# A change to a kernel

A Trainium2 kernel in Tile for eight cores. Each change is traced through the code before it is run; then its result is given, and at the end why.

## The inputs

From the reference program:

~~~python
D_MODEL = 2048
BATCH = 1
SEQ = 256
DEPTH = 1
MEM_LEN = 256
CONV_WIDTH = 1024
CONV_K = 31
SSM_WIDTH = 1024
SSM_GROUP = 16
SSM_GROUPS = SSM_WIDTH // SSM_GROUP
SSM_STATE = 64
XA_HEADS = 4
XA_HEAD_DIM = D_MODEL // XA_HEADS
D_FF = 5632
FFN_K = 3
EPS = 1e-6
DT_MIN = 1e-3
DT_MAX = 1e-1
IN_COLS = 2 * CONV_WIDTH + SSM_WIDTH + 2 * D_MODEL
kernel_name = "griffin_gated_conformer_s5_hybrid"
~~~

The reference program's inputs, by name, type and shape, before any split over the cores:

~~~text
x: bfloat16 [1, 256, 2048]
mem: bfloat16 [1, 256, 2048]
mix_norm_g: bfloat16 [1, 2048]
w_in: bfloat16 [1, 2048, 7168]
conv_dw_w: bfloat16 [1, 31, 1024]
conv_dw_b: bfloat16 [1, 1024]
conv_ln_g: bfloat16 [1, 1024]
conv_ln_b: bfloat16 [1, 1024]
conv_w_pw: bfloat16 [1, 1024, 2048]
ssm_a_re: bfloat16 [1, 64, 64]
ssm_a_im: bfloat16 [1, 64, 64]
ssm_log_dt: bfloat16 [1, 64]
ssm_b_re: bfloat16 [1, 64, 64, 16]
ssm_b_im: bfloat16 [1, 64, 64, 16]
ssm_c_re: bfloat16 [1, 64, 16, 64]
ssm_c_im: bfloat16 [1, 64, 16, 64]
ssm_d: bfloat16 [1, 1024]
ssm_w_glu: bfloat16 [1, 1024, 4096]
w_out: bfloat16 [1, 2048, 2048]
xa_norm_g: bfloat16 [1, 2048]
mem_norm_g: bfloat16 [1, 2048]
xa_w_q: bfloat16 [1, 2048, 2048]
xa_w_kv: bfloat16 [1, 2048, 4096]
xa_w_o: bfloat16 [1, 2048, 2048]
ffn_norm_g: bfloat16 [1, 2048]
ffn_w_up: bfloat16 [1, 2048, 11264]
ffn_dw_w: bfloat16 [1, 3, 11264]
ffn_w_down: bfloat16 [1, 5632, 2048]
final_norm_g: bfloat16 [2048]
~~~

## The kernel

This version passes the check below.

~~~python
import math
from concourse import mybir
import concourse.bass as bass
from concourse.masks import make_identity
BF = mybir.dt.bfloat16
F = mybir.dt.float32
H = mybir.dt.float16
A = mybir.AluOpType
ACT = mybir.ActivationFunctionType
X = mybir.AxisListType.X
AX = ("core_a", "core_b", "hbm")
G = [list(range(8))]
EPS = 1e-6
MAGIC = 12582912.0
TWO_PI = 6.2831845
S5 = 86016
GW = 123648
HC = 135936
def input_shard_spec():
    return {
        "mem": (None, None, AX),
        "xa_norm_g": (None, AX),
        "mem_norm_g": (None, AX),
        "ffn_norm_g": (None, AX),
        "conv_dw_w": (None, None, AX),
        "conv_dw_b": (None, AX),
        "conv_ln_g": (None, AX),
        "conv_ln_b": (None, AX),
        "conv_w_pw": (None, None, AX),
        "ssm_a_re": (None, AX, None),
        "ssm_a_im": (None, AX, None),
        "ssm_log_dt": (None, AX),
        "ssm_b_re": (None, AX, None, None),
        "ssm_b_im": (None, AX, None, None),
        "ssm_c_re": (None, AX, None, None),
        "ssm_c_im": (None, AX, None, None),
        "ssm_d": (None, AX),
        "w_out": (None, None, AX),
        "xa_w_q": (None, AX, None),
        "xa_w_o": (None, None, AX),
        "ffn_w_down": (None, AX, None),
    }
def kernel(tc, ins, outs):
    nc = tc.nc
    V, S, T, P, SY = nc.vector, nc.scalar, nc.tensor, nc.gpsimd, nc.sync
    sync_dep = mybir.DependencyInfo(mybir.DependencyClass.Sync, mybir.DependencyReason.DATA)
    pid = SY.partition_id()
    pidv = V.partition_id()
    with (
        tc.sbuf_pool(name="sb", bufs=1) as pool,
        tc.sbuf_pool(name="ov", bufs=1) as ov,
        tc.psum_pool(name="ps", bufs=8) as pp,
        tc.manual_schedule(),
    ):
        def sb(shape, dt, name):
            return pool.tile(shape, dt, name=name)
        def ob(shape, dt, name, off):
            return ov.tile(shape, dt, name=name, offset=off)
        def bank(name, dt=F):
            n = 512 if dt == F else 1024
            return pp.tile([128, n], dt, name=name, tag="bank")
        chain = []
        def wload(out, in_, depth=2, after=None):
            d = SY.dma_start(out=out, in_=in_)
            if after is not None:
                tc.add_manual_dep(d.ins, after.ins.name, sync_dep, reason="leave the queue to an exchange")
            if len(chain) >= depth:
                tc.add_manual_dep(d.ins, chain[-depth].ins.name, sync_dep, reason="pace weights")
            chain.append(d)
            return d
        def wloads(tile, src, parts=2, depth=2):
            n = tile.shape[1] // parts
            for i in range(parts):
                wload(tile[:, i * n : (i + 1) * n], src[:, i * n : (i + 1) * n], depth)
        cur = [None, None, 0]
        def opencc(outs_, stream):
            closecc()
            g = tc.collective(replica_groups=G, shared_outs=outs_, sems=len(outs_), stream=stream)
            cur[:] = [g, g.__enter__(), 0]
        def closecc():
            if cur[0] is not None:
                cur[0].__exit__(None, None, None)
                cur[0] = None
        def send(dst, src, **kw):
            cc = cur[1]
            r = cc.sems[cur[2]]
            cur[2] += 1
            inc = cc.remote_dma_broadcast_einops(dst, src, remote_sem=r, **kw)
            cc.wait_inc(r, inc, acquire=[dst])
        xs = ob([128, 2, 2048], BF, "xs", 77824)
        xv = ins["x"][0].rearrange("(a p) d -> p a d", p=128)
        vecg = sb([16, 128], BF, "vecg")
        vecs = sb([39, 128], BF, "vecs")
        ldt = sb([4, 2], BF, "ldt")
        Bn = sb([128, 2, 4, 16], BF, "Bn")
        Cn = sb([128, 2, 64], BF, "Cn")
        xo = sb([128, 2, 256], BF, "xo")
        ms = sb([128, 2, 256], BF, "ms")
        onb = sb([128, 1], BF, "onb")
        V.memset(onb[:], 1.0)
        dmy = sb([128, 1], F, "dmy")
        SY.dma_start(out=xs[:, :, 0:512], in_=xv[:, :, 0:512])
        S.dma_start(out=vecg[:], in_=ins["mix_norm_g"][0].rearrange("(r c) -> r c", c=128))
        SY.dma_start(out=xs[:, :, 512:1024], in_=xv[:, :, 512:1024])
        S.activation(dmy[:], onb[:], ACT.Exp)
        S.dma_start(out=ldt[:], in_=ins["ssm_log_dt"][0].rearrange("(j g) -> j g", g=2))
        SY.dma_start(out=xs[:, :, 1024:1536], in_=xv[:, :, 1024:1536])
        S.dma_start(out=vecs[0:4, :], in_=ins["ssm_a_re"][0].rearrange("(j g) p -> j (g p)", g=2))
        SY.dma_start(out=xs[:, :, 1536:2048], in_=xv[:, :, 1536:2048])
        S.dma_start(out=vecs[4:8, :], in_=ins["ssm_a_im"][0].rearrange("(j g) p -> j (g p)", g=2))
        wv = ins["w_in"][0].rearrange("(k p) c -> p k c", p=128)
        win = ob([128, 16, 896], BF, "win", 0)
        w_ssm, w_ca, w_cb, w_ga, w_gb = (win[:, :, 0:128], win[:, :, 128:256], win[:, :, 256:384], win[:, :, 384:640], win[:, :, 640:896])
        wloads(w_ssm, wv[:, :, bass.ds(2048 + pid * 128, 128)], 2, 3)
        S.dma_start(out=vecs[8:39, :], in_=ins["conv_dw_w"][0])
        for i, nm in enumerate(("ssm_b_re", "ssm_b_im")):
            S.dma_start(out=Bn[:, i], in_=ins[nm][0].rearrange("(j g) p h -> (g p) j h", g=2))
        XAG, MEG, FFG, DWB, SSD, LNG, LNB = 0, 2, 4, 6, 7, 8, 9
        wloads(w_ga, wv[:, :, bass.ds(3072 + pid * 256, 256)], 2, 3)
        for i, nm in enumerate(("ssm_c_re", "ssm_c_im")):
            SY.dma_start(out=Cn[:, i], in_=ins[nm][0].rearrange("g h p -> (g h) p"))
        SY.dma_start(out=xo[:], in_=xv[:, :, bass.ds(pid * 256, 256)])
        SY.dma_start(out=ms[:], in_=ins["mem"][0].rearrange("(a p) d -> p a d", p=128))
        wloads(w_cb, wv[:, :, bass.ds(1024 + pid * 128, 128)], 2, 3)
        wloads(w_ca, wv[:, :, bass.ds(pid * 128, 128)], 2, 3)
        wloads(w_gb, wv[:, :, bass.ds(5120 + pid * 256, 256)], 2, 3)
        kvv = ins["xa_w_kv"][0].rearrange("(k p) c -> p k c", p=128)
        wkv = ob([128, 16, 512], BF, "wkv", 28672)
        wloads(wkv[:, :, 0:256], kvv[:, :, bass.ds(pid * 256, 256)])
        gv = ins["ssm_w_glu"][0].rearrange("(k p) c -> p k c", p=128)
        wpw = ob([128, 8, 256], BF, "wpw", GW)
        wgl = ob([128, 8, 512], BF, "wgl", GW + 4096)
        wload(wgl[:, :, 256:512], gv[:, :, bass.ds(2048 + pid * 256, 256)])
        wload(wgl[:, :, 0:256], gv[:, :, bass.ds(pid * 256, 256)])
        wload(wpw[:], ins["conv_w_pw"][0].rearrange("(k p) c -> p k c", p=128))
        wq = sb([128, 2, 2048], BF, "wq")
        wloads(wq, ins["xa_w_q"][0].rearrange("(k p) c -> p k c", p=128))
        idf = sb([128, 128], F, "idf")
        make_identity(nc, idf[:])
        nhalf = sb([128, 2], F, "nhalf")
        P.memset(nhalf[:], -0.5)
        tix = ob([128, 256], F, "tix", HC + 4096)
        P.iota(tix[:], pattern=[[1, 256]], base=0, channel_multiplier=0, allow_small_or_imprecise_dtypes=True)
        bd = ob([128, 2, 640], BF, "bd", S5 + 12288)
        P.memset(bd[:], 0.0)
        vecp = sb([10, 128], BF, "vecp")
        r0 = 0
        for nm, n in (("xa_norm_g", 2), ("mem_norm_g", 2), ("ffn_norm_g", 2), ("conv_dw_b", 1), ("ssm_d", 1), ("conv_ln_g", 1), ("conv_ln_b", 1)):
            P.dma_start(out=vecp[r0 : r0 + n, :], in_=ins[nm][0].rearrange("(r c) -> r c", c=128))
            r0 += n
        epst = sb([128, 1], F, "epst")
        V.memset(epst[:], EPS)
        onh = sb([128, 1], H, "onh")
        V.memset(onh[:], 1.0)
        hp = sb([128, 30 + 256], H, "hp")
        V.memset(hp[:, 0:30], 0.0)
        ubs = [sb([128, 258], BF, f"ub{i}") for i in range(3)]
        for u in ubs:
            V.memset(u[:, 0:2], 0.0)
        idb = sb([128, 128], BF, "idb")
        V.tensor_copy(idb[:], idf[:])
        idh = sb([128, 128], H, "idh")
        V.tensor_copy(idh[:], idf[:])
        mask8 = sb([128, 8], BF, "mask8")
        mg2 = sb([128, 2], BF, "mg2")
        with nc.allow_low_precision("0/1 mask"):
            V.tensor_reduce(mask8[:], idf[:].rearrange("p (g h) -> p g h", h=16), X, A.add)
            V.tensor_reduce(mg2[:], idf[:].rearrange("p (g h) -> p g h", h=64), X, A.add)
        sel8 = sb([8, 8, 16], BF, "sel8")
        V.tensor_copy(sel8[:], idf[0:8, 0:8].unsqueeze(2).to_broadcast([8, 8, 16]))
        idg = sb([128, 16], F, "idg")
        V.tensor_reduce(idg[:], idf[:].rearrange("k (q p) -> k p q", q=8), X, A.add)
        tokm = sb([128, 8, 16], F, "tokm")
        V.tensor_scalar(tokm[:], idg[:].unsqueeze(1).to_broadcast([128, 8, 16]), 1.0 / 2048, None, A.mult)
        def rsqrt_cols(dst, src, scale):
            V.tensor_scalar(dst, src, scale, EPS, A.mult, A.add)
            return P.tensor_tensor(dst, dst, nhalf[0 : dst.shape[0], 0 : dst.shape[1]], A.pow)
        def bcast_cols(col, name, eng=None, split=1):
            ps = bank("bc_" + name)
            if split == 1:
                hl_ = sb([128, 1, 2], H, "hl_" + name)
                V.tensor_copy(hl_[:, 0], col)
            elif split:
                hl_ = sb([128, 2, 2], BF, "hl_" + name)
                V.tensor_copy(hl_[:, 0], col)
                V.tensor_tensor(hl_[:, 1], col, hl_[:, 0], A.subtract)
            for a in range(2):
                for n in range(split or 1):
                    w = hl_[:, n, a : a + 1] if split else col[:, a : a + 1]
                    T.matmul(ps[:, a * 128 : (a + 1) * 128], w.to_broadcast([128, 128]), (idf, idh, idb)[split][:], start=n == 0, stop=n == (split or 1) - 1)
            t = sb([128, 256], F, "rb_" + name)
            (S.copy if eng is None or eng is S else eng.tensor_copy)(t[:], ps[:, 0:256])
            return t
        def vec_T(src, n, name, copy=True):
            ps = bank("pv_" + name, BF)
            T.transpose(ps[:, 0:n], src[:, :], idb[0:n, 0:n])
            t = sb([128, n], F, "vT_" + name)
            if not copy:
                return t, ps
            V.tensor_copy(t[:], ps[:, 0:n])
            return t
        def proj(w, src, col, ps, ks=range(16)):
            for k in ks:
                T.matmul(ps, w[:, k, col : col + 128], src[:, k // 2, k % 2, :], start=k == 0, stop=k == 15)
        vG = vec_T(vecg, 16, "g")
        xall = ob([128, 8, 2, 256], H, "xall", 69632)
        xsq = sb([128, 8], F, "xsq")
        sc = sb([128, 20, 4], F, "sc")
        dt_, ar, u1, mg, phi, cs, sn, t1, t2, nr, ni, den, zr, zi, k1, fr, k2, t3, t4, mdt = (sc[:, i] for i in range(20))
        def x_chunk(q):
            ptx = bank(f"ptx{q}", BF)
            pv = ptx[:].rearrange("p (k t) -> p k t", k=4)
            for k in range(4):
                for a in range(2):
                    T.transpose(pv[:, k, a * 128 : (a + 1) * 128], xs[:, a, (q * 4 + k) * 128 : (q * 4 + k + 1) * 128], idb[:])
            for k in range(4):
                kc = q * 4 + k
                V.tensor_scalar(xall[:, kc // 2, kc % 2], pv[:, k], vG[:, kc : kc + 1], None, A.mult)
        def x_sq(q2):
            for a in range(2):
                jk = ob([128, 1024], BF, "jk", HC + a * 2048)
                S.activation(jk[:], xs[:, a, q2 * 1024 : (q2 + 1) * 1024], ACT.Square, accum_out=xsq[:, a * 2 + q2 : a * 2 + q2 + 1])
        ldb = sb([4, 128], BF, "ldb")
        dw2 = sb([128, 31], BF, "dw2")
        xcol = sb([128, 2], F, "xcol")
        dgw = ob([128, 31, 128], BF, "dgw", S5 + 29696)
        def dgw_part(k0, k1_):
            P.tensor_tensor(dgw[:, k0:k1_], idb[:].unsqueeze(1).to_broadcast([128, k1_ - k0, 128]), dw2[:, k0:k1_].unsqueeze(2).to_broadcast([128, k1_ - k0, 128]), A.mult)
        def frac(out, u, tmp):
            V.tensor_scalar(tmp, u, MAGIC, MAGIC, A.add, A.subtract)
            V.tensor_tensor(out, u, tmp, A.subtract)
        for g in range(2):
            V.tensor_copy(ldb[:, g * 64 : (g + 1) * 64], ldt[:, g : g + 1].to_broadcast([4, 64]))
        x_chunk(0)
        x_chunk(1)
        x_sq(0)
        pld = bank("pld", BF)
        T.transpose(pld[:, 0:4], ldb[:, :], idb[0:4, 0:4])
        S.activation(dt_, pld[:, 0:4], ACT.Exp)
        vS, pvs = vec_T(vecs, 39, "s", False)
        ai = vS[:, 4:8]
        x_chunk(2)
        x_chunk(3)
        x_sq(1)
        us = sb([128, 256], H, "us")
        pu = bank("pu")
        proj(w_ssm, xall, 0, pu[:, 0:256])
        V.reduce_sum(xcol[:], xsq[:, 0:4].rearrange("p (a q) -> p a q", a=2), axis=X)
        rsqrt_cols(xcol[:], xcol[:], 1.0 / 2048)
        V.tensor_copy(vS[:], pvs[:, 0:39])
        V.tensor_scalar(dw2[:], vS[:, 8:39], 0.5, None, A.mult)
        V.tensor_scalar(ar, vS[:, 0:4], -1e-4, None, A.min)
        V.tensor_tensor(mdt, dt_, ar, A.mult)
        V.tensor_tensor(u1, dt_, ai, A.mult)
        S.activation(mg, mdt, ACT.Exp)
        for i in range(2):
            for g in range(2):
                V.tensor_tensor(bd[:, i].rearrange("p (j x) -> p j x", x=160)[:, :, g * 16 : g * 16 + 16], Bn[:, i], mg2[:, g : g + 1].unsqueeze(2).to_broadcast([128, 4, 16]), A.mult)
        for k0 in range(0, 31, 8):
            dgw_part(k0, min(31, k0 + 8))
        cd = ob([128, 2, 8, 64], BF, "cd", HC)
        for i in range(2):
            P.tensor_tensor(cd[:, i], Cn[:, i].unsqueeze(1).to_broadcast([128, 8, 64]), mask8[:].unsqueeze(2).to_broadcast([128, 8, 64]), A.mult)
        pwb = bank("pwb", BF)
        for i in range(2):
            for j in range(4):
                T.transpose(pwb[:, (i * 4 + j) * 128 : (i * 4 + j + 1) * 128], bd[:, i, j * 128 : (j + 1) * 128], idb[:])
        WB = ob([128, 8, 128], BF, "WB", S5 + 24576)
        S.activation(WB[:].rearrange("p a b -> p (a b)"), pwb[:], ACT.Copy)
        S.activation(dmy[:], nhalf[:, 0:1], ACT.Sin)
        V.tensor_scalar(u1, u1, 1.0 / (2 * math.pi), None, A.mult)
        frac(phi, u1, k1)
        rx_ = bcast_cols(xcol[:], "x", V, 0)
        V.tensor_tensor(us[:], pu[:, 0:256], rx_[:], A.mult)
        pvp = bank("pv_p", BF)
        T.transpose(pvp[:, 0:10], vecp[:, :], idb[0:10, 0:10])
        vP = sb([128, 10], F, "vT_p")
        S.copy(vP[:], pvp[:, 0:10])
        ang = ob([128, 4, 256], F, "ang", S5 + 18432)
        kk = ob([128, 4, 256], F, "kk", HC + 5120)
        tc_ = ob([128, 4, 256], BF, "tc_", S5)
        ts_ = ob([128, 4, 256], BF, "ts_", S5 + 2048)
        hs = ob([128, 4, 256], H, "hs", HC + 12288)
        def table(jp):
            js = slice(2 * jp, 2 * jp + 2)
            for j in (2 * jp, 2 * jp + 1):
                V.tensor_scalar(ang[:, j], tix[:], phi[:, j : j + 1], None, A.mult)
            V.tensor_scalar(kk[:, js], ang[:, js], MAGIC, MAGIC, A.add, A.subtract)
            V.tensor_tensor(kk[:, js], ang[:, js], kk[:, js], A.subtract)
        def table_act(jp):
            js = slice(2 * jp, 2 * jp + 2)
            S.activation(hs[:, js], kk[:, js], ACT.Sin, scale=TWO_PI / 2)
            S.activation(hs[:, js], hs[:, js], ACT.Square, scale=math.sqrt(2.0))
            S.activation(ts_[:, js], kk[:, js], ACT.Sin, scale=TWO_PI)
        pgs = [bank(f"pg{i}") for i in range(2)]
        def gate_mm(i, w, c, ks=range(16)):
            proj(w, xall, c * 128, pgs[i][:, c * 256 : (c + 1) * 256], ks)
        gate_mm(0, w_ga, 0, range(8))
        pbs = [bank(f"pb{n}") for n in range(4)]
        for jp in range(2):
            for i in range(2):
                for j in range(2):
                    T.matmul(pbs[jp * 2 + i][:, j * 256 : (j + 1) * 256], WB[:, i * 4 + jp * 2 + j, :], us[:], start=True, stop=True)
        gate_mm(0, w_ga, 0, range(8, 16))
        gate_mm(0, w_ga, 1)
        table(0)
        table_act(0)
        table(1)
        bu = ob([128, 2, 4, 256], BF, "bu", S5 + 4096)
        zin = ob([128, 2, 4, 256], BF, "zin", S5 + 8192)
        zz = ob([128, 2, 4, 256], BF, "zz", S5 + 12288)
        tm = ob([128, 4, 4, 256], BF, "tm", S5 + 16384)
        for i in range(2):
            (S.copy if i == 0 else V.tensor_copy)(bu[:, i, 0:2].rearrange("p j t -> p (j t)"), pbs[i][:])
        table_act(1)
        V.tensor_scalar(tc_[:, 0:2], hs[:, 0:2], -1.0, 1.0, A.mult, A.add)
        V.tensor_scalar(t3, phi, 0.25, None, A.add)
        frac(fr, t3, k2)
        S.activation(sn, phi, ACT.Sin, scale=TWO_PI)
        S.activation(cs, fr, ACT.Sin, scale=TWO_PI)
        def s5_in(jp):
            js = slice(2 * jp, 2 * jp + 2)
            V.tensor_tensor(tm[:, 0, js], bu[:, 0, js], tc_[:, js], A.mult)
            V.tensor_tensor(tm[:, 3, js], bu[:, 0, js], ts_[:, js], A.mult)
            V.tensor_tensor(tm[:, 1, js], bu[:, 1, js], ts_[:, js], A.mult)
            V.tensor_tensor(tm[:, 2, js], bu[:, 1, js], tc_[:, js], A.mult)
            V.tensor_tensor(zin[:, 0, js], tm[:, 0, js], tm[:, 1, js], A.add)
            V.tensor_tensor(zin[:, 1, js], tm[:, 2, js], tm[:, 3, js], A.subtract)
        def s5_scan(j):
            for i in range(2):
                V.tensor_tensor_scan(zz[:, i, j], mg[:, j : j + 1].to_broadcast([128, 256]), zin[:, i, j], 0.0, A.mult, A.add)
        def s5_out(jp):
            js = slice(2 * jp, 2 * jp + 2)
            V.tensor_tensor(tm[:, 0, js], zz[:, 0, js], tc_[:, js], A.mult)
            V.tensor_tensor(tm[:, 1, js], zz[:, 1, js], ts_[:, js], A.mult)
            V.tensor_tensor(tm[:, 2, js], zz[:, 0, js], ts_[:, js], A.mult)
            V.tensor_tensor(tm[:, 3, js], zz[:, 1, js], tc_[:, js], A.mult)
        pt = bank("pt_m", BF)
        ptv = pt[:, 0:512].rearrange("p (c t) -> p c t", c=2)
        for c in range(2):
            for a in range(2):
                T.transpose(ptv[:, c, a * 128 : (a + 1) * 128], ms[:, a, c * 128 : (c + 1) * 128], idb[:])
        pcb = bank("pcb")
        proj(w_cb, xall, 0, pcb[:, 0:256])
        for i in range(2):
            S.copy(bu[:, i, 2:4].rearrange("p j t -> p (j t)"), pbs[2 + i][:])
        S.activation(dmy[:], onb[:], ACT.Tanh)
        s5_in(0)
        cb = sb([128, 256], F, "cb")
        V.tensor_tensor(cb[:], pcb[:, 0:256], rx_[:], A.mult)
        S.activation(cb[:], cb[:], ACT.Tanh, scale=0.5)
        pca = bank("pca")
        proj(w_ca, xall, 0, pca[:, 0:256])
        pwc = bank("pwc", BF)
        cdv = cd[:].rearrange("p i g s -> p i (g s)")
        for i in range(2):
            for j in range(4):
                T.transpose(pwc[:, (i * 4 + j) * 128 : (i * 4 + j + 1) * 128], cdv[:, i, j * 128 : (j + 1) * 128], idb[:])
        gate_mm(1, w_gb, 0, range(8))
        xg = sb([128, 2, 256], H, "xg_m")
        for c in range(2):
            S.activation(xg[:, c], ptv[:, c], ACT.Copy, scale=vP[:, MEG + c : MEG + c + 1])
        sq = sb([128, 2, 256], BF, "sqt_m")
        S.activation(sq[:], ptv, ACT.Square)
        P.tensor_tensor(t1, ar, ar, A.mult)
        P.tensor_tensor(t2, ai, ai, A.mult)
        P.tensor_tensor(den, t1, t2, A.add)
        V.reciprocal(den, den)
        P.tensor_tensor(ni, mg, sn, A.mult)
        P.tensor_tensor(nr, mg, cs, A.mult)
        P.tensor_scalar(nr, nr, -1.0, None, A.add)
        P.tensor_tensor(t1, nr, ar, A.mult)
        P.tensor_tensor(t2, ni, ai, A.mult)
        P.tensor_tensor(t3, ni, ar, A.mult)
        P.tensor_tensor(t4, nr, ai, A.mult)
        P.tensor_tensor(zr, t1, t2, A.add)
        P.tensor_tensor(zi, t3, t4, A.subtract)
        P.tensor_tensor(zr, zr, den, A.mult)
        P.tensor_tensor(zi, zi, den, A.mult)
        P.tensor_scalar(t1, zr, -1.0, None, A.mult)
        P.tensor_scalar(t2, zi, -1.0, None, A.mult)
        mall = ob([128, 8, 2, 256], H, "all_m", 77824)
        es_m = sb([128, 8, 2], F, "es_m")
        opencc([es_m[:], mall[:]], "a")
        s5_scan(0)
        ca = sb([128, 256], F, "ca")
        V.tensor_tensor(ca[:], pca[:, 0:256], rx_[:], A.mult)
        V.scalar_tensor_tensor(hp[:, 30:286], cb[:], 1.0, ca[:], A.add, A.mult)
        s5_scan(1)
        V.tensor_scalar(tc_[:, 2:4], hs[:, 2:4], -1.0, 1.0, A.mult, A.add)
        s5_in(1)
        pcv = bank("pcv")
        def conv(k0, k1_):
            for k in range(k0, k1_):
                T.matmul(pcv[:, 0:256], dgw[:, k], hp[:, k : k + 256], start=k == 0, stop=k == 30, skip_group_check=True)
        conv(0, 5)
        psm = bank("sq_m")
        for a in range(2):
            for c in range(2):
                T.matmul(psm[:, a : a + 1], sq[:, c, a * 128 : (a + 1) * 128], onb[:], start=c == 0, stop=c == 1)
        conv(5, 31)
        gate_mm(1, w_gb, 0, range(8, 16))
        st = sb([128, 2], F, "st_m")
        WC = ob([128, 8, 128], BF, "WC", S5 + 26624)
        wct = ob([128, 4, 4, 128], BF, "wct", HC + 10240)
        for n, (i, z) in enumerate(((0, zr), (1, zi), (0, t2), (1, t1))):
            if n == 0:
                S.activation(st[:], psm[:, 0:2], ACT.Copy)
            for j in range(4):
                S.activation(wct[:, n, j], pwc[:, (i * 4 + j) * 128 : (i * 4 + j + 1) * 128], ACT.Copy, scale=z[:, j : j + 1])
        send(es_m[:], st[:], repeat="R p f -> S p R f")
        send(mall[:], xg[:], repeat="R p c f -> S p R c f")
        hes = sb([128, 8, 4], F, "hes")
        yall = ob([128, 8, 256], H, "yall", HC + 4096)
        hl = ob([128, 8, 256], H, "hl", HC)
        KA = ob([128, 8, 2, 256], H, "KA", 45056)
        opencc([hes[:], yall[:], hl[:], KA[:]], "b")
        P.tensor_tensor(WC[:, 0:4], wct[:, 0], wct[:, 1], A.subtract)
        P.tensor_tensor(WC[:, 4:8], wct[:, 2], wct[:, 3], A.add)
        dgd = sb([128, 128], BF, "dgd")
        V.tensor_scalar(dgd[:], idb[:], vP[:, SSD : SSD + 1], None, A.mult)
        s5_scan(2)
        hc = sb([128, 256], H, "hc")
        V.tensor_scalar(hc[:], pcv[:, 0:256], vP[:, DWB : DWB + 1], None, A.add)
        hsq = sb([128, 256], BF, "hsq")
        S.activation(hsq[:], hc[:], ACT.Square)
        s5_scan(3)
        colm = sb([128, 2], F, "colm")
        V.reduce_sum(colm[:], es_m[:].rearrange("p r f -> p f r"), axis=X)
        rsqrt_cols(colm[:], colm[:], 1.0 / 2048)
        s5_out(0)
        s5_out(1)
        V.tensor_tensor(tm[:, 0], tm[:, 0], tm[:, 1], A.subtract)
        V.tensor_tensor(tm[:, 2], tm[:, 2], tm[:, 3], A.add)
        kvT = sb([128, 2, 2, 256], H, "kvT")
        def kv_mm(i, c, pk=None, ks=range(16)):
            pk = bank(f"pk{i}{c}") if pk is None else pk
            proj(wkv, mall, i * 256 + c * 128, pk[:, 0:256], ks)
            return pk
        pxo = bank("pxo", BF)
        pxv = pxo[:, 0:512].rearrange("p (c t) -> p c t", c=2)
        for c in range(2):
            for a in range(2):
                T.transpose(pxv[:, c, a * 128 : (a + 1) * 128], xo[:, a, c * 128 : (c + 1) * 128], idb[:])
        phs = bank("phs")
        for a in range(2):
            T.matmul(phs[:, a : a + 1], hc[:, a * 128 : (a + 1) * 128], onh[:], start=True, stop=True)
            T.matmul(phs[:, 2 + a : 3 + a], hsq[:, a * 128 : (a + 1) * 128], onb[:], start=True, stop=True)
        hst = sb([128, 4], F, "hst")
        S.activation(hst[:], phs[:, 0:4], ACT.Copy, scale=1.0 / 1024)
        send(hes[:], hst[:], repeat="R p f -> S p R f")
        gate_mm(1, w_gb, 1)
        pk00 = kv_mm(0, 0)
        py = bank("py")
        T.matmul(py[:, 0:256], dgd[:], us[:], start=True, stop=False)
        for j in range(4):
            for q, w in ((0, 0), (2, 4)):
                T.matmul(py[:, 0:256], WC[:, w + j, :], tm[:, q, j], start=False, stop=(j == 3 and q == 2))
        y = sb([128, 256], H, "y")
        S.activation(y[:], py[:, 0:256], ACT.Gelu_apprx_tanh)
        S.activation(dmy[:], onb[:], ACT.Silu)
        lc = sb([128, 8], F, "lc")
        hm = sb([128, 4], F, "hm")
        V.reduce_sum(hm[:], hes[:].rearrange("p r f -> p f r"), axis=X)
        V.tensor_tensor(lc[:, 4:6], hm[:, 0:2], hm[:, 0:2], A.mult)
        V.tensor_tensor(lc[:, 2:4], hm[:, 2:4], lc[:, 4:6], A.subtract)
        V.tensor_scalar(lc[:, 2:4], lc[:, 2:4], 0.0, EPS, A.max, A.add)
        P.tensor_tensor(lc[:, 2:4], lc[:, 2:4], nhalf[:], A.pow)
        gt = sb([128, 2, 2, 256], F, "gt")
        for i in range(2):
            V.tensor_tensor(gt[:, i], pgs[i][:].rearrange("p (c t) -> p c t", c=2), rx_[:].unsqueeze(1).to_broadcast([128, 2, 256]), A.mult)
            S.activation(gt[:, i], gt[:, i], ACT.Tanh, scale=0.5)
        send(yall[:], y[:], repeat="R p f -> S p R f")
        d3 = sb([3, 11, 128], BF, "d3")
        d3f = d3[:].rearrange("k t c -> k (t c)")
        for src, dst, n in ((0, 0, 704), (5632 + 640, 704, 64), (5632, 768, 640)):
            SY.dma_start(out=d3f[:, dst : dst + n], in_=ins["ffn_dw_w"][0, :, bass.ds(src + pid * 704, n)])
        gq = sb([8, 256], BF, "gq")
        SY.dma_start(out=gq[:], in_=ins["final_norm_g"].rearrange("(q f) -> q f", q=8))
        wout = ob([128, 16, 256], BF, "wout", S5)
        wloads(wout, ins["w_out"][0].rearrange("(k p) c -> p k c", p=128))
        wloads(wkv[:, :, 256:512], kvv[:, :, bass.ds(2048 + pid * 256, 256)], 4)
        wo = ob([128, 16, 256], BF, "wo", S5 + 8192)
        wloads(wo, ins["xa_w_o"][0].rearrange("(k p) c -> p k c", p=128), 2, 3)
        def kv_out(i, c, pk):
            return V.tensor_tensor(kvT[:, i, c], pk[:, 0:256], rm_[:], A.mult)
        def kv_proj(i, c):
            return kv_out(i, c, kv_mm(i, c))
        V.tensor_tensor(lc[:, 6:8], hm[:, 0:2], lc[:, 2:4], A.mult)
        pk01 = kv_mm(0, 1, None, range(12))
        lnr = bcast_cols(lc[:, 2:4], "lnr")
        lnm = bcast_cols(lc[:, 6:8], "lnm", None, 2)
        rm_ = bcast_cols(colm[:], "m", S)
        kv_mm(0, 1, pk01, range(12, 16))
        hn = sb([128, 256], F, "hn")
        V.tensor_tensor(hn[:], hc[:], lnr[:], A.mult)
        V.tensor_tensor(hn[:], hn[:], lnm[:], A.subtract)
        hlo = sb([128, 256], H, "hlo")
        S.activation(hlo[:], hn[:], ACT.Silu, bias=vP[:, LNB : LNB + 1], scale=vP[:, LNG : LNG + 1])
        send(hl[:], hlo[:], repeat="R p f -> S p R f")
        kv_out(0, 0, pk00)
        kv_out(0, 1, pk01)
        send(KA[:], kvT[:, 0], repeat="R p c f -> S p R c f")
        mall2 = ob([128, 2, 8, 256], H, "mall2", 69632)
        VA = ob([128, 8, 2, 256], H, "VA", 45056 + 8192)
        srx = ob([128, 8, 258], H, "srx", S5 + 14336 + 8192 + 4160)
        PA = ob([128, 4, 2, 2, 128], H, "PA", S5 + 14336 + 8192 + 8320)
        opencc([mall2[:, 0], mall2[:, 1], srx[:], VA[:, :, 0], VA[:, :, 1], PA[:]], "a")
        xT = sb([128, 2, 256], BF, "xT")
        S.activation(xT[:], pxv, ACT.Copy)
        hxg = sb([128, 2], F, "hxg")
        V.tensor_scalar(hxg[:], vP[:, XAG : XAG + 2], 0.5, None, A.mult)
        xTg = sb([128, 2, 256], F, "xTg")
        for m in range(2):
            V.tensor_scalar(xTg[:, m], xT[:, m], vP[:, XAG + m : XAG + m + 1], None, A.mult)
        WqT = ob([128, 16, 2, 128], BF, "WqT", 45056 + 16384)
        for q in range(4):
            pwq = bank(f"pwq{q}", BF)
            for d in range(4):
                for kt in range(2):
                    T.transpose(pwq[:, (d * 2 + kt) * 128 : (d * 2 + kt + 1) * 128], wq[:, kt, (q * 4 + d) * 128 : (q * 4 + d + 1) * 128], idb[:])
            (S.copy if q % 2 == 0 else V.tensor_copy)(WqT[:, q * 4 : q * 4 + 4].rearrange("p d k c -> p (d k c)"), pwq[:])
        tgb = sb([128, 2, 256], F, "tgb")
        yb = ob([128, 2, 256], F, "yb", S5 + 18432)
        ya = ob([128, 2, 256], F, "ya", S5 + 16384)
        mix = sb([128, 2, 256], H, "mix")
        for c in range(2):
            pgb = bank(f"pgb{c}")
            for r in range(8):
                T.matmul(pgb[:, 0:256], wgl[:, r, 256 + c * 128 : 256 + (c + 1) * 128], yall[:, r], start=r == 0, stop=r == 7)
            S.activation(tgb[:, c], pgb[:, 0:256], ACT.Tanh, scale=0.5)
            pga = bank(f"pga{c}")
            for r in range(8):
                T.matmul(pga[:, 0:256], wgl[:, r, c * 128 : (c + 1) * 128], yall[:, r], start=r == 0, stop=r == 7)
            V.scalar_tensor_tensor(yb[:, c], tgb[:, c], 1.0, pga[:, 0:256], A.add, A.mult)
            V.scalar_tensor_tensor(yb[:, c], gt[:, 1, c], 1.0, yb[:, c], A.add, A.mult)
        for c in range(2):
            pya = bank(f"pya{c}")
            for r in range(8):
                T.matmul(pya[:, 0:256], wpw[:, r, c * 128 : (c + 1) * 128], hl[:, r], start=r == 0, stop=r == 7)
            V.scalar_tensor_tensor(ya[:, c], gt[:, 0, c], 1.0, pya[:, 0:256], A.add, A.mult)
            mix_i = V.scalar_tensor_tensor(mix[:, c], yb[:, c], 0.5, ya[:, c], A.mult, A.add)
            send(mall2[:, c], mix[:, c], repeat="R p f -> S p R f")
        Mt = ob([128, 2, 1024], H, "Mt", HC + 10240)
        for hp_ in range(2):
            for kt in range(2):
                pm = bank(f"pm{kt}{hp_}")
                for hh in range(2):
                    h = hp_ * 2 + hh
                    for d in range(4):
                        T.matmul(pm[:, hh * 256 : (hh + 1) * 256], WqT[:, h * 4 + d, kt, :], KA[:, h * 2 + d // 2, d % 2, :], start=d == 0, stop=d == 3)
                S.activation(Mt[:, kt, hp_ * 512 : (hp_ + 1) * 512], pm[:], ACT.Copy, scale=512 ** -0.5)
        upv = ins["ffn_w_up"][0].rearrange("(k p) c -> p k c", p=128)
        wupa = ob([128, 16, 704], BF, "wupa", 0)
        wupb = ob([128, 16, 704], BF, "wupb", 22528)
        def wup_part(n, after=None, depth=3):
            half, k4 = n % 8 // 4, n % 4
            c0, c1 = ((0, 384), (384, 704))[half]
            wload((wupa, wupb)[n // 8][:, k4 * 4 : k4 * 4 + 4, c0:c1], upv[:, k4 * 4 : k4 * 4 + 4, bass.ds(n // 8 * 5632 + pid * 704 + c0, c1 - c0)], depth, after=after)
        wup_part(0, mix_i)
        wup_part(1)
        x2 = ob([128, 2, 256], F, "x2", GW + 0)
        x2g = ob([128, 2, 256], H, "x2g", GW + 2048)
        sq2 = ob([128, 2, 256], BF, "sq2", GW + 3072)
        pw0 = [bank("pwo0"), bank("pwo1")]
        for c in range(2):
            for m in range(2):
                for r in range(8):
                    T.matmul(pw0[m][:, 0:256], wout[:, 2 * r + c, m * 128 : (m + 1) * 128], mall2[:, c, r], start=(c == 0 and r == 0), stop=(c == 1 and r == 7))
        for m in range(2):
            V.scalar_tensor_tensor(x2g[:, m], pw0[m][:, 0:256], hxg[:, m : m + 1], xTg[:, m], A.mult, A.add)
        for m in range(2):
            V.scalar_tensor_tensor(x2[:, m], pw0[m][:, 0:256], 0.5, xT[:, m], A.mult, A.add)
            S.activation(sq2[:, m], x2[:, m], ACT.Square)
        sp = ob([128, 4, 2, 258], H, "sp", S5 + 14336 + 8192)
        pSs = [bank(f"pS{n}") for n in range(4)]
        for kt in range(2):
            for n in range(4):
                a, c = n // 2, n % 2
                T.matmul(pSs[n][:], x2g[:, kt, a * 128 : (a + 1) * 128], Mt[:, kt, c * 512 : (c + 1) * 512], start=kt == 0, stop=kt == 1)
        pq = bank("pq")
        for a in range(2):
            for kt in range(2):
                T.matmul(pq[:, a : a + 1], sq2[:, kt, a * 128 : (a + 1) * 128], onb[:], start=kt == 0, stop=kt == 1)
        for n in range(4):
            a, c = n // 2, n % 2
            (V.tensor_copy if c == 0 else S.copy)(sp[:, 2 * c : 2 * c + 2, a, 0:256], pSs[n][:].rearrange("p (h m) -> p h m", h=2))
        for a in range(2):
            V.tensor_scalar(sp[:, :, a, 256:258], pq[:, a : a + 1].unsqueeze(1).to_broadcast([128, 4, 2]), 1.0 / 2048, None, A.mult)
        send(srx[:], sp[:].rearrange("p h a f -> p (h a) f"), rearrange="R p S f -> S p R f")
        pk10 = kv_mm(1, 0)
        v0_i = kv_out(1, 0, pk10)
        send(VA[:, :, 0], kvT[:, 1, 0], repeat="R p f -> S p R f")
        S.activation(dmy[:], onb[:], ACT.Exp)
        pk11 = kv_mm(1, 1)
        v1_i = kv_out(1, 1, pk11)
        send(VA[:, :, 1], kvT[:, 1, 1], repeat="R p f -> S p R f")
        paq = bank("paq")
        for r in range(8):
            T.matmul(paq[:, 0:1], idh[:], srx[:, r, 256:257], start=r == 0, stop=r == 7)
        pa = bank("pa")
        for r in range(8):
            T.matmul(pa[:, 0:256], idh[:], srx[:, r, 0:256], start=r == 0, stop=r == 7)
        sm = sb([128, 8], F, "sm")
        rsqrt_cols(sm[:, 1:2], paq[:, 0:1], 1.0)
        V.reduce_max(sm[:, 2:3], pa[:, 0:256], axis=X)
        V.scalar_tensor_tensor(sm[:, 3:4], sm[:, 2:3], -1.0, sm[:, 1:2], A.mult, A.mult)
        pe = sb([128, 256], H, "pe")
        S.activation(pe[:], pa[:, 0:256], ACT.Exp, bias=sm[:, 3:4], scale=sm[:, 1:2], accum_out=sm[:, 4:5])
        V.reciprocal(sm[:, 5:6], sm[:, 4:5])
        pdg = sb([128, 128], H, "pdg")
        V.tensor_scalar(pdg[:], idh[:], sm[:, 5:6], None, A.mult)
        wup_part(2, v0_i)
        wup_part(3, v1_i)
        VO = ob([128, 8, 256], H, "VO", 77824 + 4096)
        pvo = [bank(f"pvo{h}") for h in range(4)]
        def vo_half(c, hs_):
            for h in hs_:
                for mt in range(2):
                    for d in (c, c + 2):
                        T.matmul(pvo[h][:, mt * 256 : (mt + 1) * 256], VA[:, h * 2 + d // 2, c, mt * 128 : (mt + 1) * 128], wo[:, h * 4 + d, :], start=(c == 0 and d == 0 and mt == 0), stop=(c == 1 and d == 3), skip_group_check=True)
        vo_half(0, range(4))
        ppt = bank("ppt")
        for mt in range(2):
            T.matmul(ppt[:, mt * 128 : (mt + 1) * 128], pe[:, mt * 128 : (mt + 1) * 128], pdg[:], start=True, stop=True)
        PT = sb([128, 2, 128], H, "PT")
        pt_i = V.tensor_copy(PT[:].rearrange("p m t -> p (m t)"), ppt[:, 0:256])
        send(PA[:].rearrange("p h a m t -> p (h a) m t"), PT[:], repeat="R p m t -> S p R m t")
        x3a = ob([128, 2, 8, 256], BF, "x3a", S5)
        es3 = sb([128, 8, 2], F, "es3")
        opencc([x3a[:, 0], x3a[:, 1], es3[:]], "b")
        x2f = ob([128, 2, 256], F, "x2f", GW + 9216)
        for m in range(2):
            V.tensor_scalar(x2f[:, m], x2[:, m], vP[:, FFG + m : FFG + m + 1], None, A.mult)
        vo_half(1, range(4))
        vo_i = None
        for h in range(4):
            i_ = (S.copy if h % 2 == 0 else V.tensor_copy)(VO[:, h * 2 : h * 2 + 2].rearrange("p m c -> p (m c)"), pvo[h][:])
            vo_i = i_ if h == 1 else vo_i
        wup_part(4, pt_i)
        wup_part(5)
        x3 = ob([128, 2, 256], F, "x3", GW + 4096)
        x3g = ob([128, 2, 256], BF, "x3g", GW + 6144)
        x3h = ob([128, 2, 256], H, "x3h", GW + 7168)
        sq3 = ob([128, 2, 256], BF, "sq3", GW + 8192)
        for c in range(2):
            px = bank(f"px{c}")
            for hm in range(8):
                T.matmul(px[:, 0:256].rearrange("p (a t) -> p a t", a=2), VO[:, hm, c * 128 : (c + 1) * 128], PA[:, hm // 2, :, hm % 2, :], start=hm == 0, stop=hm == 7)
            V.scalar_tensor_tensor(x3g[:, c], px[:, 0:256], vP[:, FFG + c : FFG + c + 1], x2f[:, c], A.mult, A.add)
            V.tensor_tensor(x3[:, c], px[:, 0:256], x2[:, c], A.add)
            S.activation(sq3[:, c], x3[:, c], ACT.Square)
            send(x3a[:, c], x3g[:, c], repeat="R p f -> S p R f")
        pd3 = bank("pd3", BF)
        for t in range(11):
            T.transpose(pd3[:, t * 4 : t * 4 + 3], d3[:, t, :], idb[0:3, 0:3])
        dw3 = sb([128, 11, 4], F, "dw3")
        V.tensor_copy(dw3[:, :, 0:3], pd3[:, 0:44].rearrange("p (t k) -> p t k", k=4)[:, :, 0:3])
        pgf = bank("pgf")
        T.matmul(pgf[:, 0:256], sel8[:].rearrange("q b p -> q (b p)"), gq[:], start=True, stop=True)
        gF = ob([128, 256], BF, "gF", HC + 14336)
        S.activation(gF[:], pgf[:, 0:256], ACT.Copy)
        pq3 = bank("pq3")
        for a in range(2):
            for c in range(2):
                T.matmul(pq3[:, a : a + 1], sq3[:, c, a * 128 : (a + 1) * 128], onb[:], start=c == 0, stop=c == 1)
        st3 = sb([128, 2], F, "st_x3")
        st_i = S.activation(st3[:], pq3[:, 0:2], ACT.Copy)
        send(es3[:], st3[:], repeat="R p f -> S p R f")
        for n in range(6, 16):
            wup_part(n, st_i if n == 6 else None, 4)
        wdn = ob([128, 6, 2048], BF, "wdn", 45056)
        for k in range(5):
            for c in range(2):
                wload(wdn[:, k, c * 1024 : (c + 1) * 1024], ins["ffn_w_down"][0, k * 128 : (k + 1) * 128, c * 1024 : (c + 1) * 1024], 4)
        wload(wdn[0:64, 5], ins["ffn_w_down"][0, 640:704], 4)
        for c in range(2):
            V.tensor_copy(x3h[:, c].rearrange("p (a s t) -> p s a t", a=2, s=8), x3[:, c].rearrange("p (s a t) -> p s a t", s=8, a=2))
        px3 = bank("px3", H)
        xpad = ob([128, 2048], H, "xpad", S5 + 14336)
        x3t = ob([128, 256], H, "x3t", S5 + 18432)
        P.memset(xpad[:], 0.0)
        for a in range(2):
            for c in range(2):
                T.transpose(px3[:, (a * 2 + c) * 128 : (a * 2 + c + 1) * 128], x3h[:, c, a * 128 : (a + 1) * 128], idh[:])
        V.tensor_copy(xpad[:, bass.ds(pidv * 256, 256)], px3[:, 256:512])
        S.activation(x3t[:], px3[:, 0:256], ACT.Copy)
        def perm(ap):
            return ap.rearrange("p (a s t) -> p s a t", a=2, s=8)
        def nat(ap):
            return ap.rearrange("p (s a t) -> p s a t", s=8, a=2)
        act = ob([128, 6, 256], BF, "act", S5 + 8192)
        sg = ob([128, 6, 256], BF, "sg", S5 + 11264)
        val5 = sb([64, 256], BF, "val5")
        part = ob([128, 2, 2048], H, "part", 69632)
        frx = ob([128, 2, 8, 256], H, "frx", 69632 + 8192)
        col3 = sb([128, 2], F, "col_r3")
        w5 = ob([128, 16, 128], BF, "w5", 69632)
        def up_mm(j, pj, c):
            wj = w5[:] if j == 5 else wupa[:, :, j * 128 : (j + 1) * 128] if j < 5 else wupb[:, :, (j - 6) * 128 : (j - 5) * 128]
            for r in range(8):
                T.matmul(pj[:, 0:256], wj[:, 2 * r + c], x3a[:, c, r], start=(c == 0 and r == 0), stop=(c == 1 and r == 7))
        def up_out(j, pj):
            ub = ubs[j % 3]
            V.tensor_tensor(ub[:, 2:258], pj[:, 0:256], r3[:], A.mult)
            cv = pool.tile([128, 256], F, name="cv", tag="cv", bufs=2)
            V.tensor_scalar(cv[:], ub[:, 2:258], dw3[:, j, 2 : 3], None, A.mult)
            V.scalar_tensor_tensor(cv[:], ub[:, 1:257], dw3[:, j, 1 : 2], cv[:], A.mult, A.add)
            V.scalar_tensor_tensor(cv[:], ub[:, 0:256], dw3[:, j, 0 : 1], cv[:], A.mult, A.add)
            if j < 5:
                S.activation(sg[:, j], cv[:], ACT.Silu)
            elif j == 5:
                S.activation(sg[0:64, 5], cv[0:64], ACT.Silu)
                S.activation(dmy[:], onb[:], ACT.Sqrt)
                V.tensor_copy(val5[:], cv[64:128])
                V.tensor_tensor(perm(act[0:64, 5]), nat(sg[0:64, 5]), nat(val5[:]), A.mult)
            else:
                V.tensor_tensor(perm(act[:, j - 6]), nat(sg[:, j - 6]), nat(cv[:]), A.mult)
        for n, j in enumerate((0, 1, 2, 3, 4, 6, 7, 8, 9, 10, 5)):
            if n == 0:
                pj0_, pj1_ = bank("pj0"), bank("pj1")
                up_mm(0, pj0_, 0)
                up_mm(1, pj1_, 0)
                up_mm(0, pj0_, 1)
                pj = pj0_
            elif n == 1:
                up_mm(1, pj1_, 1)
                pj = pj1_
            else:
                pj = bank(f"pj{j}")
                up_mm(j, pj, 0)
                up_mm(j, pj, 1)
            if n == 0:
                V.reduce_sum(col3[:], es3[:].rearrange("p r f -> p f r"), axis=X)
                rsqrt_cols(col3[:], col3[:], 1.0 / 2048)
                held = pj
                continue
            if n == 1:
                r3 = bcast_cols(col3[:], "r3")
                up_out(0, held)
            up_out(j, pj)
            if n == 3:
                P.tensor_copy(w5[:, :, 0:64], wupa[:, :, 640:704])
            if n == 7:
                P.tensor_copy(w5[:, :, 64:128], wupb[:, :, 640:704])
            if n == 8:
                fall = ob([128, 2, 8, 256], BF, "fall", 0)
                fl = ob([128, 2, 8, 256], H, "fl", 8192)
                rs = sb([128, 2, 8], F, "rs")
                opencc([frx[:, 0], fl[:, 0], rs[:, 0], frx[0:96, 1], frx[96:128, 1], fl[:, 1], rs[:, 1]], "a")
        order = (0, 1, 2, 3, 4, 5)
        ov_ = outs[0][0].rearrange("(s a p) (q f) -> a (p q) s f", s=8, a=2, q=8)
        fss = []
        def reduce_half(a):
            f4 = ob([128, 4, 256], H, "f4", S5 + 22528 + a * 6144)
            f2 = ob([128, 2, 256], H, "f2", S5 + 24576 + a * 6144)
            fz = ob([128, 256], H, "fz", S5 + 25600 + a * 6144)
            V.tensor_tensor(f4[:], frx[:, a, 0:4], frx[:, a, 4:8], A.add)
            V.tensor_tensor(f2[:], f4[:, 0:2], f4[:, 2:4], A.add)
            V.tensor_tensor(fz[:], f2[:, 0], f2[:, 1], A.add)
            fs = sb([128, 4], F, f"fs{a}")
            junk = ob([128, 256], BF, "junk", S5 + 26624 + a * 6144)
            S.activation(junk[:], fz[:], ACT.Square, accum_out=fs[:, 0:1])
            fg = ob([128, 256], H, "fg", S5 + 27136 + a * 6144)
            V.tensor_tensor(fg[:], fz[:], gF[:], A.mult)
            send(fl[:, a], fg[:], repeat="R (q p) f -> S (p q) R f", sizes=dict(q=8))
            fss.append(fs)
        def norm_half(a):
            pn = bank(f"pn{a}")
            T.matmul(pn[:, 0:1], tokm[:].rearrange("k q p -> k (q p)"), fss[a][:, 0:1], start=True, stop=True)
            S.activation(fss[a][:, 1:2], pn[:, 0:1], ACT.Sqrt, bias=epst[:])
        def recip_half(a):
            V.reciprocal(fss[a][:, 2:3], fss[a][:, 1:2])
            send(rs[:, a], fss[a][:, 2:3], repeat="R (q p) f -> S (p q) (R f)", sizes=dict(q=8))
        def finish_half(a, on):
            for h in range(2):
                for r in range(h * 4, h * 4 + 4):
                    if on[r] == "S":
                        S.activation(fall[:, a, r], fl[:, a, r], ACT.Copy, scale=rs[:, a, r : r + 1])
                    else:
                        (P if on[r] == "P" else V).tensor_scalar(fall[:, a, r], fl[:, a, r], rs[:, a, r : r + 1], None, A.mult)
                SY.dma_start(out=ov_[a][:, h * 4 : h * 4 + 4], in_=fall[:, a, h * 4 : h * 4 + 4])
        def send_part(a, q0=0, q1=8):
            send(frx[q0 * 16 : q1 * 16, a], part[:, a, q0 * 256 : q1 * 256], rearrange="R (S p) (q f) -> S (q p) R f", sizes=dict(p=16, q=q1 - q0))
        def down_mm(a, c0, n_, j, pf, start, stop):
            kk_ = 64 if j == 5 else 128
            T.matmul(pf[:, 0:n_], act[0:kk_, j, a * 128 : (a + 1) * 128], wdn[0:kk_, j, c0 : c0 + n_], start=start, stop=stop)
        pf0 = [bank(f"pf0{q}") for q in range(4)]
        for n, j in enumerate(order):
            for q in range(4):
                down_mm(0, q * 512, 512, j, pf0[q], n == 0, n == 5)
        for q in range(4):
            (V.tensor_copy if q % 2 == 0 else S.copy)(part[:, 0, q * 512 : (q + 1) * 512], pf0[q][:])
        own = part[:, 0, bass.ds(pidv * 256, 256)]
        V.tensor_tensor(own, own, x3t[:], A.add)
        send_part(0)
        for q, (c0, n_) in enumerate(((0, 512), (512, 512), (1024, 512), (1536, 256), (1792, 256))):
            pf = bank(f"pf1{q}")
            for n, j in enumerate(order):
                down_mm(1, c0, n_, j, pf, n == 0, n == 5)
            if q == 2:
                norm_half(0)
            V.tensor_tensor(part[:, 1, c0 : c0 + n_], pf[:, 0:n_], xpad[:, c0 : c0 + n_], A.add)
            if q == 0:
                reduce_half(0)
            if q == 2:
                recip_half(0)
                send_part(1, 0, 6)
        send_part(1, 6, 8)
        finish_half(0, "SSSVVVSP")
        reduce_half(1)
        norm_half(1)
        recip_half(1)
        finish_half(1, "VVVSVVSP")
        closecc()
~~~

## The check

Each version is built for the chip and then run in the instruction-level simulator with its race detector on. The run must end, and the outputs must be finite and agree with the reference within bounds. A version can fail by a data race, a semaphore race, a deadlock, NaN or inf, wrong values, a read of memory that it has not written, or a refusal by the build. The simulator fills memory that was never written with NaN and refuses most reads of bytes that still belong to an earlier tile. Tile gives a tile its slot at its first write; tiles of one tag take their slots in the order in which the code first writes them, while other ready work may be reordered; a deadlock over slots is found when the kernel is built.

## Change 1, to the kernel above

~~~diff
--- before.py
+++ after.py
@@ -46,6 +46,7 @@
     sync_dep = mybir.DependencyInfo(mybir.DependencyClass.Sync, mybir.DependencyReason.DATA)
     pid = SY.partition_id()
     pidv = V.partition_id()
+    pidt = T.partition_id()
     with (
         tc.sbuf_pool(name="sb", bufs=1) as pool,
         tc.sbuf_pool(name="ov", bufs=1) as ov,
@@ -127,14 +128,14 @@
         kvv = ins["xa_w_kv"][0].rearrange("(k p) c -> p k c", p=128)
         wkv = ob([128, 16, 512], BF, "wkv", 28672)
         wloads(wkv[:, :, 0:256], kvv[:, :, bass.ds(pid * 256, 256)])
+        wq = sb([128, 2, 2048], BF, "wq")
+        wloads(wq, ins["xa_w_q"][0].rearrange("(k p) c -> p k c", p=128))
         gv = ins["ssm_w_glu"][0].rearrange("(k p) c -> p k c", p=128)
         wpw = ob([128, 8, 256], BF, "wpw", GW)
         wgl = ob([128, 8, 512], BF, "wgl", GW + 4096)
         wload(wgl[:, :, 256:512], gv[:, :, bass.ds(2048 + pid * 256, 256)])
         wload(wgl[:, :, 0:256], gv[:, :, bass.ds(pid * 256, 256)])
         wload(wpw[:], ins["conv_w_pw"][0].rearrange("(k p) c -> p k c", p=128))
-        wq = sb([128, 2, 2048], BF, "wq")
-        wloads(wq, ins["xa_w_q"][0].rearrange("(k p) c -> p k c", p=128))
         idf = sb([128, 128], F, "idf")
         make_identity(nc, idf[:])
         nhalf = sb([128, 2], F, "nhalf")
@@ -478,10 +479,8 @@
         gq = sb([8, 256], BF, "gq")
         SY.dma_start(out=gq[:], in_=ins["final_norm_g"].rearrange("(q f) -> q f", q=8))
         wout = ob([128, 16, 256], BF, "wout", S5)
-        wloads(wout, ins["w_out"][0].rearrange("(k p) c -> p k c", p=128))
-        wloads(wkv[:, :, 256:512], kvv[:, :, bass.ds(2048 + pid * 256, 256)], 4)
-        wo = ob([128, 16, 256], BF, "wo", S5 + 8192)
-        wloads(wo, ins["xa_w_o"][0].rearrange("(k p) c -> p k c", p=128), 2, 3)
+        wov = ins["w_out"][0].rearrange("(k p) c -> p k c", p=128)
+        wload(wout[:, 0:8], wov[:, 0:8])
         def kv_out(i, c, pk):
             return V.tensor_tensor(kvT[:, i, c], pk[:, 0:256], rm_[:], A.mult)
         def kv_proj(i, c):
@@ -499,8 +498,12 @@
         S.activation(hlo[:], hn[:], ACT.Silu, bias=vP[:, LNB : LNB + 1], scale=vP[:, LNG : LNG + 1])
         send(hl[:], hlo[:], repeat="R p f -> S p R f")
         kv_out(0, 0, pk00)
-        kv_out(0, 1, pk01)
+        k1_i = kv_out(0, 1, pk01)
         send(KA[:], kvT[:, 0], repeat="R p c f -> S p R c f")
+        wload(wout[:, 8:16], wov[:, 8:16], after=k1_i)
+        wloads(wkv[:, :, 256:512], kvv[:, :, bass.ds(2048 + pid * 256, 256)], 4)
+        wo = ob([128, 16, 256], BF, "wo", S5 + 8192)
+        wloads(wo, ins["xa_w_o"][0].rearrange("(k p) c -> p k c", p=128), 2, 3)
         mall2 = ob([128, 2, 8, 256], H, "mall2", 69632)
         VA = ob([128, 8, 2, 256], H, "VA", 45056 + 8192)
         srx = ob([128, 8, 258], H, "srx", S5 + 14336 + 8192 + 4160)
@@ -660,6 +663,20 @@
         T.matmul(pgf[:, 0:256], sel8[:].rearrange("q b p -> q (b p)"), gq[:], start=True, stop=True)
         gF = ob([128, 256], BF, "gF", HC + 14336)
         S.activation(gF[:], pgf[:, 0:256], ACT.Copy)
+        w5 = ob([128, 16, 128], BF, "w5", 69632)
+        def up_mm(j, pj, c):
+            wj = w5[:] if j == 5 else wupa[:, :, j * 128 : (j + 1) * 128] if j < 5 else wupb[:, :, (j - 6) * 128 : (j - 5) * 128]
+            if j < 3:
+                for r in range(1, 8):
+                    q = (pidt + r) & 7
+                    T.matmul(pj[:, 0:256], wj[:, bass.ds(2 * q + c, 1)].rearrange("p k m -> p (k m)"), x3a[:, c, bass.ds(q, 1)].rearrange("p r f -> p (r f)"), start=False, stop=(c == 1 and r == 7))
+                return
+            for r in range(8):
+                T.matmul(pj[:, 0:256], wj[:, 2 * r + c], x3a[:, c, r], start=(c == 0 and r == 0), stop=(c == 1 and r == 7))
+        pjs = [bank(f"pj{j}") for j in range(3)]
+        for c in range(2):
+            for j in range(3):
+                T.matmul(pjs[j][:, 0:256], wupa[:, bass.ds(2 * pidt + c, 1), j * 128 : (j + 1) * 128].rearrange("p k m -> p (k m)"), x3g[:, c], start=c == 0, stop=False)
         pq3 = bank("pq3")
         for a in range(2):
             for c in range(2):
@@ -695,11 +712,6 @@
         part = ob([128, 2, 2048], H, "part", 69632)
         frx = ob([128, 2, 8, 256], H, "frx", 69632 + 8192)
         col3 = sb([128, 2], F, "col_r3")
-        w5 = ob([128, 16, 128], BF, "w5", 69632)
-        def up_mm(j, pj, c):
-            wj = w5[:] if j == 5 else wupa[:, :, j * 128 : (j + 1) * 128] if j < 5 else wupb[:, :, (j - 6) * 128 : (j - 5) * 128]
-            for r in range(8):
-                T.matmul(pj[:, 0:256], wj[:, 2 * r + c], x3a[:, c, r], start=(c == 0 and r == 0), stop=(c == 1 and r == 7))
         def up_out(j, pj):
             ub = ubs[j % 3]
             V.tensor_tensor(ub[:, 2:258], pj[:, 0:256], r3[:], A.mult)
@@ -718,7 +730,7 @@
                 V.tensor_tensor(perm(act[:, j - 6]), nat(sg[:, j - 6]), nat(cv[:]), A.mult)
         for n, j in enumerate((0, 1, 2, 3, 4, 6, 7, 8, 9, 10, 5)):
             if n == 0:
-                pj0_, pj1_ = bank("pj0"), bank("pj1")
+                pj0_, pj1_ = pjs[0:2]
                 up_mm(0, pj0_, 0)
                 up_mm(1, pj1_, 0)
                 up_mm(0, pj0_, 1)
@@ -727,7 +739,7 @@
                 up_mm(1, pj1_, 1)
                 pj = pj1_
             else:
-                pj = bank(f"pj{j}")
+                pj = pjs[j] if j < 3 else bank(f"pj{j}")
                 up_mm(j, pj, 0)
                 up_mm(j, pj, 1)
             if n == 0:
~~~

### Trace

1. The diff, hunk by hunk.
- `pidt = T.partition_id()`: a core index held on TensorE.
- `wq` and its two loads move ahead of the `wgl`/`wpw` loads on SY's paced chain.
- The `wout` load becomes two single loads of 8 k-rows. The second, with the `wkv[:, :, 256:512]` and `wo` loads, moves below `send(KA...)`.
- `k1_i` names the second K evacuation, and gates the second `wout` half.
- `w5` and `up_mm` move up. `up_mm` gains a branch for j < 3 with register-held slices of `wupa` and `x3a`.
- Three "bank" tiles `pjs` and six matmuls on the core's own `x3g` are added ahead of `pq3`.
- The old `w5`/`up_mm` go, and the loop takes its first three banks from `pjs`.

2. The moved `wq`. Does anything read it earlier, or lose bytes to it? Its reader is `T.transpose(pwq[:, ...], wq[:, kt, ...])`, much later. The size is 2 × 2048 × 2 = 8192 bytes per partition, in pool `sb`, as before, so the total does not grow. `wpw` and `wgl` have fixed offsets, `GW` and `GW + 4096`, and their readers (`pgb`, `pga`, `pya`) also come later. The chain only reorders predecessors that are all earlier DMAs, so no cycle arises.

3. The `wout` split. Coverage: `wout[:, 0:8]` from `wov[:, 0:8]` and `wout[:, 8:16]` from `wov[:, 8:16]` make all 16 k-rows. The reader `wout[:, 2 * r + c, ...]` runs from 0 to 15 and stands after both. The tile lies at S5..S5+8192, over `tc_`, `ts_` and `bu`. Their last readers, `s5_out(1)` and `s5_in(1)`, precede the first load in code, and Tile orders the reuse. That closes.

4. Can SY stall for ever on `after=k1_i`? `k1_i` needs `pk01` and `rm_`. `pk01` needs `wkv[:, :, 0:256]`, loaded long before, and `mall`, received from sends before it. V's earlier work needs `lnr`/`lnm`, hence `hes`, sent earlier. `send(hl...)` and `send(KA...)` are both written above the gated load, so neither of these two exchanges waits on something behind it. `d3` and `gq` are also loaded above it. No dependency runs from `k1_i` back to the gated DMAs.

5. The moved `wkv` half and `wo`. The first reader of `wkv[:, :, 256:512]` is `kv_mm(1, 0)`, after `send(srx...)`; that of `wo` is `vo_half`. Both stand below the loads under the same names. `wo` lies at S5+8192..S5+16384, over `zin` and `zz`, whose readers are `s5_scan` and `s5_out`, earlier still. Neither `ya` (S5+16384) nor `yb` (S5+18432) meets it. `wup_part(0, mix_i)` still follows all of them on the chain.

6. The own-core matmuls: is `wupa` filled for them? They read columns `j * 128` to `(j + 1) * 128` for j = 0, 1, 2, hence 0 to 384. In `wup_part`, n = 0..3 gives half 0, columns 0..384, with `k4` = 0, 1, 2, 3, hence k-rows 0..15. Parts 0 and 1 are issued after `mix`, 2 and 3 after `pdg`, 4 and 5 after PT. All of parts 0 to 3 precede the new matmuls in code. Whichever k-row the register picks is written and lies behind a tracked DMA. Parts 6 and 7 write columns 384..704 only, so they neither supply nor disturb these bytes.

7. Does part 6 now wait in a circle? `wup_part(6)` waits on `st_i`, which reads `pq3`, whose matmuls stand behind the six new ones on TensorE. Those wait on parts 0 to 3, or on 4 and 5 as well if the register slice is tracked broadly. Parts 4 and 5 wait on `pt_i`, older than all this. The chain is acyclic, only slower.

8. Which rows does the register name? Core p uses `2 * pidt + c`: for p = 0, c = 0 it is row 0, for p = 3, c = 1 row 7, for p = 7, c = 1 row 15. The core holds model columns p·256 + c·128, as `xo` from `xv[:, :, bass.ds(pid * 256, 256)]` shows. The gathered `x3a[:, c, r]` was paired with row 2r + c before. The local `x3g[:, c]` is the source of the send, `BF` like `x3a`, with the same 256 tokens. The products therefore match the removed r = p term.

9. The rotating branch by hand. For p = 0: r = 1..7 gives q = 1..7. For p = 3: 4, 5, 6, 7, 0, 1, 2. For p = 7: 8 & 7 = 0, then 1..6. Each peer appears once and p never. With two c values there are 14 terms plus 2 local ones, making 16 in all. That is complete.

10. Accumulation flags. Bank `pjs[j]` gets start at the local c = 0 matmul, False at c = 1, and False for all 14 others, with stop only at c = 1, r = 7. The Trainium skill's PSUM page states that a start clears the written-bits of its own bank only, and two live tiles do not share a bank. `pq3`, `px3` and the `r3` broadcast in between therefore cannot clear the `pjs` bits. For j ≥ 3 the old flags stand. For j = 0 the loop order is c = 0, then j = 1's c = 0, then c = 1, so the stop is still last.

11. Slots of tag "bank". First writes run `px0`, `px1`, `pd3`, `pgf`, `pj0`, `pj1`, `pj2`, `pq3`, `px3`, `bc_r3`, `pj3`, and so on. Does holding three banks starve a later one? `pq3` is freed by `st_i`, `px3` by two copies, and `pd3` and `pgf` by theirs, none of which needs `pjs`. At `bc_r3` the three `pjs` are live, leaving five. The evacuation `up_out(0, held)` needs only `r3`. The order of first writes (j = 0, 1, 2 inside c = 0) agrees with the creation order. No deadlock over slots.

12. Reads of `x3a` at a register offset: are they behind the receipt? `send(x3a[:, c], ...)` does `cc.wait_inc(r, inc, acquire=[dst])` over all eight slots of that c, so any q falls inside an acquired region. The local matmul reads `x3g`, written by V in the same loop; its bytes at GW+6144..7168 have no later tenant.

13. `w5` created early: does it take bytes at 69632 from `mall2` too soon? Its first write is still `P.tensor_copy(w5[:, :, 0:64], ...)` at n = 3, and the slot comes with that write. `part` and `frx` are first written later than that. Unchanged.

14. Operand forms. `wj[:, bass.ds(2 * q + c, 1)].rearrange("p k m -> p (k m)")` merges a dim of size 1 (step 704) with 128 contiguous elements, giving [128, 128]. The moving operand is [128, 256]. Partitions stay in dim 0, as the skill's SBUF page requires, and the element step is 1. Whether the builder merges a size-1 dim of foreign step, and bounds `& 7`, is not printed. Register offsets into SBUF already occur as `part[:, 0, bass.ds(pidv * 256, 256)]`, on V rather than on TensorE. The doubt stays small but open.

15. Weighing. No fault of order, coverage, rows, flags or slots was found. The riskiest new access is the register-indexed `wupa`/`x3g` pair ahead of the gather. The part indices 0..3 covering columns 0..384, and `start=c == 0` in a bank of its own, close it. What remains is a possible build refusal over the dynamic operand form. The forecast is a pass.

Verdict before the run: it passes the check (chance of passing: 83 in 100).

### Result

The version passed the check.

## Why change 1 passed

A near version read memory that it had not written, or went out of bounds:

~~~text
concourse.bass_interp.WorkerFailure: Worker process crashed during simulation: 5 (exit code 1), 6 (exit code 1), 7 (exit code 1), 8 (exit code 1)
Worker 5 raised RuntimeError: Attempt to read data for sbuf tensor wupa_946 (id: 114) accessed memory that's potentially conflicting with
- win_131 (line 59, id: 16)
(The other workers' errors are in this exception's `raised`, and on stderr.)
~~~

From that version to this one:

~~~diff
--- before.py
+++ after.py
@@ -480,8 +480,6 @@
         SY.dma_start(out=gq[:], in_=ins["final_norm_g"].rearrange("(q f) -> q f", q=8))
         wout = ob([128, 16, 256], BF, "wout", S5)
-        wloads(wout, ins["w_out"][0].rearrange("(k p) c -> p k c", p=128))
-        wloads(wkv[:, :, 256:512], kvv[:, :, bass.ds(2048 + pid * 256, 256)], 4)
-        wo = ob([128, 16, 256], BF, "wo", S5 + 8192)
-        wloads(wo, ins["xa_w_o"][0].rearrange("(k p) c -> p k c", p=128), 2, 3)
+        wov = ins["w_out"][0].rearrange("(k p) c -> p k c", p=128)
+        wload(wout[:, 0:8], wov[:, 0:8])
         def kv_out(i, c, pk):
             return V.tensor_tensor(kvT[:, i, c], pk[:, 0:256], rm_[:], A.mult)
@@ -501,6 +499,10 @@
         send(hl[:], hlo[:], repeat="R p f -> S p R f")
         kv_out(0, 0, pk00)
-        kv_out(0, 1, pk01)
+        k1_i = kv_out(0, 1, pk01)
         send(KA[:], kvT[:, 0], repeat="R p c f -> S p R c f")
+        wload(wout[:, 8:16], wov[:, 8:16], after=k1_i)
+        wloads(wkv[:, :, 256:512], kvv[:, :, bass.ds(2048 + pid * 256, 256)], 4)
+        wo = ob([128, 16, 256], BF, "wo", S5 + 8192)
+        wloads(wo, ins["xa_w_o"][0].rearrange("(k p) c -> p k c", p=128), 2, 3)
         mall2 = ob([128, 2, 8, 256], H, "mall2", 69632)
         VA = ob([128, 8, 2, 256], H, "VA", 45056 + 8192)
@@ -665,5 +667,5 @@
         def up_mm(j, pj, c):
             wj = w5[:] if j == 5 else wupa[:, :, j * 128 : (j + 1) * 128] if j < 5 else wupb[:, :, (j - 6) * 128 : (j - 5) * 128]
-            if j < 4:
+            if j < 3:
                 for r in range(1, 8):
                     q = (pidt + r) & 7
@@ -672,7 +674,7 @@
             for r in range(8):
                 T.matmul(pj[:, 0:256], wj[:, 2 * r + c], x3a[:, c, r], start=(c == 0 and r == 0), stop=(c == 1 and r == 7))
-        pjs = [bank(f"pj{j}") for j in range(4)]
+        pjs = [bank(f"pj{j}") for j in range(3)]
         for c in range(2):
-            for j in range(4):
+            for j in range(3):
                 T.matmul(pjs[j][:, 0:256], wupa[:, bass.ds(2 * pidt + c, 1), j * 128 : (j + 1) * 128].rearrange("p k m -> p (k m)"), x3g[:, c], start=c == 0, stop=False)
         pq3 = bank("pq3")
@@ -738,5 +740,5 @@
                 pj = pj1_
             else:
-                pj = pjs[j] if j < 4 else bank(f"pj{j}")
+                pj = pjs[j] if j < 3 else bank(f"pj{j}")
                 up_mm(j, pj, 0)
                 up_mm(j, pj, 1)
~~~

The riskiest point is the new local matmul, which reads `wupa[:, bass.ds(2 * pidt + c, 1), j * 128 : (j + 1) * 128]` before all of `wupa` is loaded. In `wup_part`, n = 0..3 load columns 0..384 of k-rows 0..15, while n = 4..7 load columns 384..704, four k-rows each. Parts 0 to 5 are issued above the matmul. Parts 6 and 7, which bring rows 8..15 of columns 384..704, are issued below it, behind `st_i`. With `for j in range(3)` the last column read is 383, so every row any core picks is already loaded.

The near version ran `range(4)`. Its j = 3 read columns 384..512, filled only for rows 0..7. Cores 0 to 3 pick rows 0..7 and cores 4 to 7 pick rows 8..15. The message names workers 5 to 8, which are cores 4 to 7 counted from one. Row 8 of `wupa` starts at byte 8 × 1408 = 11264, inside `win` at 0..28672, and the message reports `wupa_946` still conflicting with `win_131`.

The deciding rule is the code's load order together with the checker's refusal of bytes that still belong to an earlier tile.

The trace in hindsight. Step 6 decided it: it worked out from `wup_part` that parts 0 to 3 fill columns 0..384 for k-rows 0..15 and that the reads stop at 384. Step 15 ranked that access as the riskiest. The near version's failure confirms both. Step 14 left open whether the builder accepts the register-indexed, size-1-dim operands on TensorE; the pass settles that the build accepts them and the simulator runs them, and shows nothing about the chip (not run). Step 7 also touched code that is not printed, the tracking of a register slice, but its answer holds either way.

To carry over. When a matmul on a register-chosen weight row is moved ahead of the remaining loads of a tile, list which load parts precede it and check their columns and rows for every core's index, not only core 0's.
